# A change to a kernel

A Trainium2 kernel in raw Bass. Each change is traced through the code before it is run; then its result is given, and at the end why.

## The inputs

From the reference program:

~~~python
D_MODEL = 1024
BATCH = 1
SEQ = 256
DEPTH = 2
DEC_BATCH = 1
DEC_SEQ = 256
PAST_LEN = 128
GRID_W = 64
Q_BLOCK = 128
ROPE_THETA = 10000.0
EPS = 1e-6
N_HEADS_A = 8
N_KV_HEADS_A = 2
HEAD_DIM_A = 64
N_HEADS_B = 8
QK_NOPE_DIM = 64
QK_ROPE_DIM = 32
V_DIM_B = 64
Q_LORA = 256
KV_LORA = 128
WIDTH_A = N_HEADS_A * HEAD_DIM_A
WIDTH_B = N_HEADS_B * V_DIM_B
D_MIX = WIDTH_A + WIDTH_B
KV_WIDTH_A = N_KV_HEADS_A * HEAD_DIM_A
D_IN = WIDTH_A + 2 * KV_WIDTH_A + Q_LORA + KV_LORA + QK_ROPE_DIM
D_FF = 2816
CONV_W = 3
N_MOD = 6
kernel_name = "hybrid_gqa_mla_convffn_encoder"
_drawn_inputs = setup_inputs
def setup_inputs(seed: int = 0) -> dict:
    key = jax.random.key(seed)
    ks = jax.random.split(key, 24)
    f32 = jnp.float32
    def nrm(k, shape, scale):
        return jax.random.normal(k, shape, f32) * scale
    def gain(k, shape):
        return 1.0 + 0.02 * jax.random.normal(k, shape, f32)
    return {
        "x_prompt": nrm(ks[0], (BATCH, SEQ, D_MODEL), 1.0),
        "x_sample": nrm(ks[1], (DEC_BATCH, DEC_SEQ, D_MODEL), 1.0),
        "c_prompt": nrm(ks[2], (BATCH, D_MODEL), 1.0),
        "c_sample": nrm(ks[3], (DEC_BATCH, D_MODEL), 1.0),
        "w_ada": nrm(ks[4], (DEPTH, D_MODEL, N_MOD * D_MODEL), 0.02),
        "b_ada": nrm(ks[5], (DEPTH, N_MOD * D_MODEL), 0.01),
        "g_attn": gain(ks[6], (DEPTH, D_MODEL)),
        "w_in": nrm(ks[7], (DEPTH, D_MODEL, D_IN), D_MODEL ** -0.5),
        "g_q_a": gain(ks[8], (DEPTH, HEAD_DIM_A)),
        "g_k_a": gain(ks[9], (DEPTH, HEAD_DIM_A)),
        "g_cq": gain(ks[10], (DEPTH, Q_LORA)),
        "w_uq": nrm(ks[11], (DEPTH, Q_LORA, N_HEADS_B * (QK_NOPE_DIM + QK_ROPE_DIM)), Q_LORA ** -0.5),
        "g_ckv": gain(ks[12], (DEPTH, KV_LORA)),
        "w_ukv": nrm(ks[13], (DEPTH, KV_LORA, N_HEADS_B * (QK_NOPE_DIM + V_DIM_B)), KV_LORA ** -0.5),
        "g_out_a": gain(ks[14], (DEPTH, WIDTH_A)),
        "g_out_b": gain(ks[15], (DEPTH, WIDTH_B)),
        "w_o": nrm(ks[16], (DEPTH, D_MIX, D_MODEL), D_MIX ** -0.5),
        "g_ffn": gain(ks[17], (DEPTH, D_MODEL)),
        "w_up": nrm(ks[18], (DEPTH, D_MODEL, 2 * D_FF), D_MODEL ** -0.5),
        "conv_w": nrm(ks[19], (DEPTH, CONV_W, 2 * D_FF), CONV_W ** -0.5),
        "conv_b": nrm(ks[20], (DEPTH, 2 * D_FF), 0.01),
        "w_down": nrm(ks[21], (DEPTH, D_FF, D_MODEL), D_FF ** -0.5),
        "g_final": gain(ks[22], (D_MODEL,)),
    }
def setup_inputs(seed=0):
    import zlib
    import numpy as np
    out = dict(_drawn_inputs(seed))
    spreads = {}
    factors = {'g_attn': 8.0,
     'g_q_a': 8.0,
     'g_k_a': 8.0,
     'g_cq': 8.0,
     'g_ckv': 6.842,
     'g_out_a': 7.082,
     'g_out_b': 7.209,
     'g_ffn': 5.532,
     'conv_b': 8.0,
     'g_final': 2.821}
    for name, (base, spread) in spreads.items():
        noise = np.random.default_rng([zlib.crc32(name.encode()), seed]).standard_normal(out[name].shape)
        drawn = base * np.exp(spread * noise) if base else spread * noise
        out[name] = __import__('jax').numpy.asarray(drawn.astype(out[name].dtype))
    for name, factor in factors.items():
        out[name] = (out[name] * factor).astype(out[name].dtype)
    return out
~~~

## The kernel

This version passes the check below. Parts that the changes do not touch are left out, as marked.

~~~python
from contextlib import ExitStack
import concourse.bass as bass
import numpy as np
from concourse import mybir
F32 = mybir.dt.float32
F32R = mybir.dt.float32r
ALU = mybir.AluOpType
ACT = mybir.ActivationFunctionType
AX_X = mybir.AxisListType.X
P = 128
D_MODEL = 1024
DEPTH = 2
SEQ = 256
NSEQ = 2
T = NSEQ * SEQ
TT = T // P
KD = D_MODEL // P
# ... lines 18 to 21 left out
HD = 64
# ... lines 23 to 30 left out
N_MOD = 6
# ... lines 32 to 53 left out
for _n in GROUPS:
    S_UP.append(_at)
    S_DOWN.append(_at + 2 * _n)
    _at += 2 * _n + KD
SLOTS = _at
def width(n):
    s = n % SLOTS
    if KD // 2 <= s < KD:
        return 2 * CHUNKS[1][1]
    if s == S_UQ + 1:
        return SLOT // 2
    return GROUPS[-1] * P if s >= S_DOWN[-1] else SLOT
assert sum(GROUPS) == FT
PC_GATTN = 0
PC_GFFN = PC_GATTN + KD
PC_GOUT = PC_GFFN + KD
PC_GCQ = PC_GOUT + KD
PC_GCKV = PC_GCQ + 2
PC_BADA = PC_GCKV + 1
PC_CW = PC_BADA + N_MOD * KD
PC_CB = PC_CW + 3 * 2 * FT
NPC = PC_CB + 2 * FT
SHIFT_A, SCALE_A, GATE_A, SHIFT_F, SCALE_F, GATE_F = range(N_MOD)
PAIRS = [("a", s, (p, p + 4)) for s in range(NSEQ) for p in range(4)]
PAIRS += [("b", s, (h, h + 1)) for s in range(NSEQ) for h in range(0, HEADS, 2)]
NP = len(PAIRS)
NA = NP // 2
def pair_tile(j):
    group, _, heads = PAIRS[j]
    return heads[0] if group == "a" else KD // 2 + heads[0] // 2
UQ_NOPE = HEADS // 2
UQ_TILES = UQ_NOPE + HEADS // 4
QR_BLOCKS = [(c, x, u) for c in range(2) for x in range(2) for u in range(2)]
N_EVENTS = 3 * KD // 2
SUM_BANK = (6, 6, 4)
GROUP_COLUMNS = (slice(0, T), slice(0, SEQ), slice(SEQ, T))
S_BANK, PT_BANK, QT_BANK, O_BANK = (0, 2), 4, 6, 7
Y_BANKS = ((0, 1), (3, 2))
QK_BLOCKS = [(0, 0, 8), (1, 8, 2)]
ORDER = [(0, SCALE_A), (0, SCALE_F), (0, GATE_A), (0, SHIFT_F), (0, GATE_F),
         (1, SHIFT_A), (1, SCALE_A), (1, GATE_A), (1, SCALE_F), (1, SHIFT_F), (1, GATE_F)]
READY = [(0, SCALE_A), (0, GATE_A), (0, SHIFT_F), (0, SCALE_F)] + ORDER[4:]
ADA_NUMBER = {v: n for n, v in enumerate(READY)}
ADA_RING = 4
# ... lines 98 to 104 stand in the diff
    if n in STREAMED:
        return K_PE + KD * STREAMED.index(n) + j
    i = DVE_SLOTS.index((n, j))
    return i if i < K_PE else i + N_PE
PC_FIRST = PC_BADA + 2 * KD
HALVED = (4, 5, 6, 7, 8, 10)
def ada_half(n, q):
    return (n + q // 4) % 2
TAIL = KD - 4
N_UPD = TAIL + 2 * (KD - TAIL)
def ada_plan():
    plan = [(("first", k), k // KD, 1) for k in range(KD - 3, KD)]
    plan += [(("in", 1), 6, 2), (("in", 3), S_UQ, 1)]
    plan += [(("stream", i), S_WO - 1, 1) for i in range(N_PE)]
    plan += [(("att", 0), S_WO - 1, 1), (("wo", 0), S_WO, 1)]
    ups = [[1, 1, 1, 2, 1, 1, 1, 1], [1, 2, 1, 2, 1, 2, 1, 1], [2, 2, 1, 1, 0, 0]]
    downs = [[0, 1, 1, 1, 1, 1, 1, 2], [0, 1, 1, 1, 1, 1, 1, 2], [0] * 8]
    for g in range(len(GROUPS)):
        plan += [(("up", g, i), S_UP[g] + 2 * i, n) for i, n in enumerate(ups[g])]
        plan += [(("down", g, m), S_DOWN[g] + m, n) for m, n in enumerate(downs[g])]
    plan = [((0,) + key, at, n) for key, at, n in plan]
    plan += [((1, "in", n), SLOTS + at, takes) for n, at, takes in ((0, 4, 2), (1, 6, 2), (3, S_UQ, 1))]
    plan += [((1, "wo", 0), SLOTS + S_WO, 1)]
    plan += [((1, "up", 0, i), SLOTS + S_UP[0] + 2 * i, 1) for i in range(GROUPS[0])]
    return plan
ADA_PLAN = ada_plan()
ADA_TAKES = {key: n for key, _, n in ADA_PLAN}
ADA_SLOT_AT = [0] * KD + [at for _, at, n in ADA_PLAN for _ in range(n)]
N_ADA = KD * len(ORDER)
assert len(ADA_SLOT_AT) == N_ADA, len(ADA_SLOT_AT)
AHEAD = 2 * RING
def behind(k):
    at = ADA_SLOT_AT[k - ADA_RING]
    if k < KD + ADA_RING:
        return (-1, -1, RING + 1, RING + 2)[k - KD]
    attention = at - at % SLOTS + S_WO - 1
    return min(at + AHEAD, attention + RING + 1) if at <= attention else at + AHEAD
ADA_BEHIND = [behind(k) for k in range(KD, N_ADA)]
ADA_BEHIND = [max(ADA_BEHIND[:k + 1]) for k in range(len(ADA_BEHIND))]
assert ADA_BEHIND[-1] < DEPTH * SLOTS
def plan_banks(L, count):
    use = {}
    def take(key, bank):
        use[key] = (bank, count[bank])
# ... lines 149 to 183 left out
def encoder_kernel(nc, x_t, c_t, c_wide, w_slots, first_slots, ada_slots, params, g_qk, g_fin, tables, q_table, ident_d, y_t):
    ctx = ExitStack()
    with ctx:
        base = [16512]
        def sem(name):
            return ctx.enter_context(nc.semaphore(name))
# ... lines 190 to 206 left out
        c_all = put("c_all", [P, NSEQ, SLOT])
# ... lines 208 to 215 left out
        mod = put("mod", [P, DEPTH, N_MOD, KD, NSEQ])
        cact = put("cact", [P, KD, NSEQ])
# ... lines 218 to 221 left out
        ident = put("ident", [P, P])
# ... lines 223 to 230 left out
        sel_t = put("sel_t", [P, NSEQ])
        part = put("part", [P, 2, KD, NSEQ])
        unread = put("unread", [P, 6 * DEPTH + 1])
        assert base[0] <= nc.sbuf_usable_end, base[0]
        qn = put("qn", [P, HEADS // 2, T], at=at_h)
        qr = put("qr", [P, HEADS // 2, T], at=at_h + 8192)
        kr_t = put("kr_t", [P, T], at=at_h + 16384)
        nmx = put("nmx", [P, NP, 4], at=at_h + 18432)
        rsum = put("rsum", [P, NP, 4], at=at_h + 18688)
        rinv = put("rinv", [P, NP, 4], at=at_h + 18944)
        q_t4 = put("q_t4", [P, 4, SEQ], at=at_h + 20480)
        kn = put("kn", [P, HEADS // 2, T], at=at_h + 24576)
        ga_hi = put("ga_hi", [P, KD // 2, T], F32R, at=at_proj)
        ga_lo = put("ga_lo", [P, KD // 2, T], F32R, at=at_proj + 8192)
        vb = put("vb", [P, TT, HEADS, HD], at=at_act)
        at_att = at_act + 8192
        ct_hi = put("ct_hi", [P, 2, T], F32R, at=at_att)
        ct_lo = put("ct_lo", [P, 2, T], F32R, at=at_att + 4096)
        ct_kv = put("ct_kv", [P, TT, D_IN], F32R, at=at_proj)
        spare_hi = put("spare_hi", [P, SPARE, SLOT], F32R, at=at_att)
        spare_lo = put("spare_lo", [P, SPARE, SLOT], F32R, at=at_att + 8192)
        prob = put("prob", [P, 2, 4, SEQ], at=at_att)
        prob_t = put("prob_t", [P, 2, 2, 2, SEQ], at=at_att + 8192)
        q_t = put("q_t", [P, 2, SEQ], at=at_att + 16384)
        ka_t = put("ka_t", [P, T], at=at_att + 18432)
        ssq_b = put("ssq_b", [P, T], at=at_att + 18432)
        kr_pad = put("kr_pad", [P, TT, 4, ROT], at=at_att + 20480)
        kr_cos = put("kr_cos", [P, TT, ROT], at=at_att + 22528)
        kr_tmp = put("kr_tmp", [P, TT, ROT], at=at_att + 23040)
        o_sq = put("o_sq", [P, 2, SEQ], at=at_att + 22528)
        first_raw = put("first_raw", [P, KD, SLOT], at=at_act)
        xn = put("xn", [P, 4, T], at=at_o)
        first_prod = put("first_prod", [P, SLOT], at=at_o + 8192)
        xg = put("xg", [P, KD, SEQ], at=at_o)
        y_tok = put("y_tok", [P, 2, D_MODEL], at=at_h)
        sq_x = put("sq_x", [P, 2, T], at=at_o + 10240)
        junk = put("junk", [P, 512], at=at_o)
        sq0 = put("sq0", [P, KD, T], at=at_proj)
        sq_qk = put("sq_qk", [P, TT, HEADS * HD], at=at_o)
        rope_tmp = put("rope_tmp", [P, TT, HEADS * HD], at=at_o + 8192)
        q_rot = put("q_rot", [P, 2, 2, T], at=at_o + 8192)
        att_prod = put("att_prod", [P, D_MODEL], at=at_o + 8192)
        sq_k = proj[:, :, C_V:C_V + P]
        c_pad = ada_prod[:, 0:KD * 32].rearrange("p (k c) -> p k c", k=KD)
        sel = sel_t[:]
        scale_bias = part[:, 1].rearrange("p k s -> p (k s)")[:, 0:KD]
# ... lines 277 to 284 stand in the diff
        ps = ctx.enter_context(nc.psum_tensor("ps", [P, 8, 512], F32))
        def qk_stat(r, h0, nh):
            return st_qk[:, r, :].rearrange("p (t h) -> p t h", t=TT)[:, :, h0:h0 + nh]
        cos_a = tab[:, 0, 0:2 * HD].rearrange("p (e d) -> p e d", e=2)
        sin_a = tab[:, 1, 0:2 * HD].rearrange("p (e d) -> p e d", e=2)
        def latent(part, i):
            if i == 2:
                return ct_kv[:, :, part * P:part * P + P]
            return (ct_hi, ct_lo)[part][:, i, :].rearrange("p (t c) -> p t c", t=TT)
        def latent_bank(i):
            return ps[:, LAT_BANK[i], :].rearrange("p (t c) -> p t c", t=TT)
        def cg(L):
            return cg_sg[:, L, 0]
        def sg_t(L):
            return cg_sg[:, L, 1]
        cos_b = tab[:, 0, 2 * HD:].rearrange("p (e d) -> p e d", e=2)
        sin_b = tab[:, 1, 2 * HD:].rearrange("p (e d) -> p e d", e=2)
        c_landed = sem("c_landed")
        first_landed = [sem(f"first_landed{k}") for k in range(KD)]
        columns_full = sem("columns_full")
        columns_taken = sem("columns_taken")
        vector_full = sem("vector_full")
        vector_done = sem("vector_done")
        scale_bias_ready = sem("scale_bias_ready")
        par_first_landed = sem("par_first_landed")
        par_landed = sem("par_landed")
        x_landed = [sem(f"x_landed{q}") for q in range(KD // 2)]
        sq0_ready = sem("sq0_ready")
        sq0_summed = sem("sq0_summed")
        sums0_full = sem("sums0_full")
        c_exp_ready = sem("c_exp_ready")
        c_wide_landed = sem("c_wide_landed")
        ident_landed = sem("ident_landed")
        loaded = sem("loaded")
        tables_landed = sem("tables_landed")
        tables_ready = sem("tables_ready")
        raw_landed = [sem(f"raw_landed{j}") for j in range(RING)]
        raw_free = sem("raw_free")
        first_half_hi = sem("first_half_hi")
        first_half_done = sem("first_half_done")
        last_half_done = sem("last_half_done")
        scale_ready = sem("scale_ready")
        hi_done = sem("hi_done")
        split_done = sem("split_done")
        quarter_done = sem("quarter_done")
        slot_free = sem("slot_free")
        ada_landed = [sem(f"ada_landed{j}") for j in range(4)]
        ada_used = sem("ada_used")
        ada_streamed = sem("ada_streamed")
# ... lines 334 to 339 stand in the diff
        free = [sem(f"bank_free{b}") for b in range(8)]
        const_ready = sem("const_ready")
        ssum_ready = sem("ssum_ready")
        sums_full = sem("sums_full")
        roots_full = sem("roots_full")
        rstd_ready = sem("rstd_ready")
        root_ready = sem("root_ready")
        xn_ready = sem("xn_ready")
        h_hi_ready = sem("h_hi_ready")
        h_ready = sem("h_ready")
        sq_q = sem("sq_q")
        lat_sq = sem("lat_sq")
        lat_ready = sem("lat_ready")
        ct_hi_ready = sem("ct_hi_ready")
        ct_ready = sem("ct_ready")
        qk_sq = sem("qk_sq")
        qk_ms = sem("qk_ms")
        qk_root = sem("qk_root")
        qk_ready = sem("qk_ready")
        kr_ready = sem("kr_ready")
        q_table_landed = sem("q_table_landed")
        krt_ready = sem("krt_ready")
        ka_ready = sem("ka_ready")
        qt_ready = sem("qt_ready")
        q_rot_ready = sem("q_rot_ready")
        qr_landed = sem("qr_landed")
        max_ready = sem("max_ready")
        exp_ready = sem("exp_ready")
        va_ready = sem("va_ready")
        qt_full = sem("qt_full")
        s_full = sem("s_full")
        pt_full = sem("pt_full")
        o_full = sem("o_full")
        o_done = sem("o_done")
        pt_ready = sem("pt_ready")
        rows_scaled = sem("rows_scaled")
        o_summed = sem("o_summed")
        last_sq = sem("last_sq")
        group_sum = sem("group_sum")
        group_root = sem("group_root")
        on_ready = sem("on_ready")
        on_hi_ready = sem("on_hi_ready")
        ot_ready = sem("ot_ready")
        x_upd = sem("x_upd")
# ... lines 384 to 400 left out
        def wait_full(eng, L, key, plus=0):
            eng.wait_ge(full[bank(key)], n_use(L, key) + 1 + plus)
        def wait_free(eng, L, key, plus=0):
# ... lines 404 to 406 left out
        def event(e):
            if e < KD // 2:
                return e, slice(0, T), ga_hi[:, e, :], ga_lo[:, e, :]
            s, p = divmod(e - KD // 2, KD // 2)
# ... lines 411 to 502 left out
        def _(pool):
# ... lines 504 to 558 left out
            for L in range(DEPTH):
# ... lines 560 to 579 left out
                if L == 0:
# ... lines 581 to 583 left out
                    nc.gpsimd.tensor_copy(c_pad[:, :, 0:NSEQ], cact[:])
# ... lines 585 to 588 left out
                def add_squares(j):
# ... lines 590 to 595 left out
                    else:
                        nc.gpsimd.tensor_tensor(o_sq[:, 0, :], o_t[:, k, c], o_t[:, k, c], ALU.mult)
                        nc.gpsimd.drain()
                        nc.gpsimd.tensor_tensor(total, total, o_sq[:, 0, :], ALU.add)
# ... lines 600 to 621 left out
        def _(pe):
            mm = nc.tensor.matmul
# ... lines 624 to 627 left out
            def product(out, stat, mov, first, last, release=0):
                hh = mm(out, stat[0], mov[0], start=first, stop=False)
                hl = mm(out, stat[0], mov[1], start=False, stop=False)
# ... lines 631 to 634 left out
                return mm(out, stat[1], mov[0], start=False, stop=last)
            def norm_sums(n, s):
                pe.wait_ge(ssum_ready, 2 * (n - 1) + s + 1)
                for t in range(2):
                    last = mm(ps[:, 6 + s, SEQ + t:SEQ + t + 1], ssum[:, (2 * s + t) * P:(2 * s + t + 1) * P], ones[:, 0:1],
                              start=True, stop=True)
                last.then_inc(sums_full, 1)
            def norm_roots(n, s):
                pe.wait_ge(rstd_ready, 2 * (n - 1) + s + 1)
                for t in range(2):
                    last = mm(ps[:, 6 + s, t * P:t * P + P], rstd[:, 2 * s + t:2 * s + t + 1].broadcast_to([P, P]), ident[:],
# ... lines 646 to 656 left out
            def latent_transposes(L, i):
                wait_free(pe, L, ("lat", i))
                for t in range(TT):
                    last = nc.tensor.transpose(ps[:, LAT_BANK[i], t * P:t * P + P], proj[:, t, i * P:i * P + P], ident[:])
# ... lines 661 to 708 left out
            def keep_warm(n, b):
                for _ in range(n):
                    mm(ps[:, b, P:2 * P], ones[:], ones[:], start=True, stop=True)
            pe.wait_ge(const_ready, 1)
            keep_warm(13, 5)
            def columns(j):
# ... lines 715 to 719 left out
                for r in range(2):
                    raw = first_raw[:, j, :] if r == 0 else ada_raw[:, j % 4, :]
                    for g in range(4):
                        last = mm(ps[32 * g:32 * g + 32, b, 0:2 * P], c_pad[:, 4 * r + g, :], raw[:, g * 2 * P:(g + 1) * 2 * P],
                                  start=r == 0, stop=r == 1)
                last.then_inc(columns_full, 1)
            def column_sums(j):
                b = 4 + j % 2
                pe.wait_ge(columns_taken, j + 1)
                for f in range(2):
                    at = 2 * P + f * NSEQ
                    last = mm(ps[:, b, at:at + NSEQ], part_sb(j)[:, f * P:f * P + P], sel, start=True, stop=True)
                last.then_inc(vector_full, 1)
            def x_sums(q):
                pe.wait_ge(sq0_summed, q + 1)
                for g in range(4):
                    last = mm(ps[32 * g:32 * g + 32, 6, 0:T], ones[:, 0:32], sq0[:, 2 * q, :], start=q == 0,
# ... lines 737 to 748 left out
            for L in range(DEPTH):
# ... lines 750 to 778 left out
                for s in range(NSEQ if L > 0 else 0):
# ... lines 780 to 821 left out
                def key_transposes():
                    wait_free(pe, L, "kat")
                    pe.wait_ge(qk_ready, len(QK_BLOCKS) * (L + 1))
                    for t in range(TT):
                        last = nc.tensor.transpose(ps[:, bank("kat"), t * P:t * P + P], proj[:, t, C_K:C_K + P], ident[:])
# ... lines 827 to 829 left out
                    for t in range(TT):
                        last = nc.tensor.transpose(ps[:, bank("krt"), t * P:t * P + P],
                                                   kr_pad[:, t].rearrange("p r d -> p (r d)"), ident[:])
                    last.then_inc(full[bank("krt")], 1)
                def fill(j):
                    pe.wait_ge(qt_ready, NA * L + j)
# ... lines 836 to 840 left out
                    for r in range(FILLS[L]):
                        _, s, heads = PAIRS[j + r]
                        for q in range(2):
                            last = nc.tensor.transpose(ps[:, QT_BANK, r * SEQ + q * P:r * SEQ + q * P + P],
                                                       proj[:, 2 * s + q, C_Q + heads[0] * P:C_Q + heads[0] * P + P], ident[:])
# ... lines 846 to 878 left out
                def scores(j):
                    group, s, heads = PAIRS[j]
                    c = slice(s * SEQ, (s + 1) * SEQ)
                    if group == "a":
                        pe.wait_ge(qt_ready, NA * L + j + 1)
# ... lines 884 to 893 left out
                    if j == NA:
                        pe.wait_ge(krt_ready, L + 1)
                        pe.wait_ge(qr_landed, 16 * len(QR_BLOCKS) * (L + 1))
                    for q in range(2):
# ... lines 898 to 903 left out
                        for n, (st, mv) in enumerate(parts):
                            for u in range(2):
                                r = slice(64 * u, 64 * u + 64)
                                last = mm(ps[:, S_BANK[j % 2] + u, q * SEQ:(q + 1) * SEQ], st[r], mv[r], start=n == 0,
                                          stop=n == len(parts) - 1)
                    last.then_inc(s_full, 1)
                def prob_transposes(j):
# ... lines 911 to 915 left out
                    for u in range(2):
                        for q in range(2):
                            for k in range(2):
                                last = nc.tensor.transpose(ps[:, PT_BANK + u, k * SEQ + q * P:k * SEQ + q * P + P],
                                                           prob[:, j % 2, 2 * u + q, k * P:k * P + P], ident[:])
                                if j == 0 and u + q + k == 0:
                                    last.then_inc(slot_free, 1)
                    last.then_inc(pt_full, 1)
                def outputs(j):
                    group, s, heads = PAIRS[j]
                    if j == 0:
                        pe.wait_ge(va_ready, 2 * L + 2)
                        pe.wait_ge(free[O_BANK], n_use(L, ("key", 3)) + 1)
                    pe.wait_ge(o_done, NP * L + j)
                    if L == 0 and j < 4 * len(STREAMED):
                        stream_select(j)
                    pe.wait_ge(pt_ready, NP * L + j + 1)
                    for k in range(2):
                        for u in range(2):
                            v = va[:, 2 * s + k, u, :] if group == "a" else vb[:, 2 * s + k, heads[u], :]
                            last = mm(ps[64 * u:64 * u + 64, O_BANK, 0:SEQ], v, prob_t[:, j % 2, u, k, :],
                                      start=(k == 0), stop=(k == 1))
                    last.then_inc(o_full, 1)
                def group_sums(n):
                    pe.wait_ge(o_summed, (NP - 1) * L + (NA, NA + 4, NP - 1)[n])
                    if n == 0:
                        pe.wait_ge(qt_ready, NA * (L + 1))
                        pe.wait_ge(part_taken, 4 * len(STREAMED))
                    elif n == 1:
                        pe.wait_ge(on_ready, N_EVENTS * L + KD // 2)
                    else:
                        pe.wait_ge(last_sq, L + 1)
                    total = ssum if n == 0 else ssq_b
                    movs = [total[:, GROUP_COLUMNS[n]]] + ([o_sq[:, 1, :]] if n == 2 else [])
                    for i, mov in enumerate(movs):
                        for g in range(4):
                            last = mm(sum_view(n)[32 * g:32 * g + 32, :], ones[:, 0:32], mov, start=i == 0, stop=i == len(movs) - 1)
                    last.then_inc(group_sum, 1)
                def stream_products(h):
                    if h == 0:
                        pe.wait_ge(c_padded, 2)
                    if h + 2 < NA:
                        pe.wait_ge(qt_ready, h + 3)
                    pe.wait_ge(part_taken, h)
                    for r in range(2):
                        k = K_PE + 2 * h + r
                        pe.wait_ge(ada_landed[k % 4], 16 * (k // 4 + 1))
                        for g in range(4):
                            last = mm(ps[32 * g:32 * g + 32, QT_BANK, 0:SEQ], c_pad[:, 4 * r + g, :],
                                      ada_raw[:, k % 4, g * SEQ:(g + 1) * SEQ], start=r == 0, stop=r == 1)
# ... lines 966 to 975 stand in the diff
                for i in range(NP + 3):
                    if i < NP:
                        scores(i)
                    if i + 1 < NA and (i + 1) % FILLS[L] == 0:
                        fill(i + 1)
                    if i == 0:
                        expand_values(2)
                        expand_values(3)
                        expand_keys(0)
                    if i == 1:
                        expand_keys(1)
                        expand_keys(2)
                    if i == 2:
                        expand_keys(3)
                    if i == NP:
                        out_part(L, 0, (0,))
                    if i == NP + 1:
                        out_part(L, 0, (1,))
                        group_sums(1)
                    if 0 <= i - 2 < NP:
                        prob_transposes(i - 2)
                    if 0 <= i - 3:
                        outputs(i - 3) if i < NP + 2 else None
                    if L == 0 and 0 <= i - 1 < 4 * len(STREAMED):
                        stream_products(i - 1)
                    if i == NA + 3:
                        group_sums(0)
                out_part(L, 0, (2, 3))
                outputs(NP - 1)
                out_part(L, 1, range(KD // 2))
                group_sums(2)
                out_part(L, 2, range(KD // 2))
                out_part(L, 3, range(KD // 2))
                for m in range(TAIL):
                    out_part(L, m, range(KD // 2, KD), int(m > 0))
                norm_tail(2 * L + 1, lambda m, s, release: half_out(L, m, s, release))
                for g, n in enumerate(GROUPS):
                    peeled = 0
                    if g == 0:
                        peeled = 1
                        def up_part(s, i, half, k, release):
                            c = slice(s * SEQ, (s + 1) * SEQ)
                            key = ("up", 0, i, half)
                            j = (L * SLOTS + S_UP[0] + 2 * i + half) % RING
# ... lines 1020 to 1066 left out
            def token_tiles(k):
                pe.wait_ge(xg_ready, k + 1)
                for t in range(2):
                    last = nc.tensor.transpose(ps[:, Y_BANKS[t][k // 4], k % 4 * P:k % 4 * P + P], xg[:, k, t * P:t * P + P], ident[:])
# ... lines 1071 to 1077 left out
            for t in range(2):
                mm(ps[:, 7, SEQ + t:SEQ + t + 1], ssum[:, (2 + t) * P:(3 + t) * P], ones[:, 0:1], start=True, stop=False)
                if t == 0:
                    pe.wait_ge(sq_ready, N_UPD * 2 * DEPTH)
                last = mm(ps[:, 7, SEQ + t:SEQ + t + 1], sq_x[:, (N_UPD - 1) % 2, (2 + t) * P:(3 + t) * P], ones[:, 0:1],
# ... lines 1083 to 1086 left out
        def _(act):
# ... lines 1088 to 1097 left out
            def make_h(n, s, k0, k1):
                L, half = divmod(n, 2)
# ... lines 1100 to 1103 left out
                for k in range(k0, k1):
                    act.wait_ge(xn_ready, 16 * n + 8 * s + k + 1)
                    A(h_hi[:, k, c], xn[:, k % 4, c], ACT.Identity, bias=mod[:, L, sh, k, s:s + 1]).then_inc(h_hi_ready, 1)
            def square(n, e):
# ... lines 1108 to 1111 left out
                if e >= TAIL:
                    s, m = divmod(e - TAIL, KD - TAIL)
# ... lines 1114 to 1174 left out
            act.dma_start(ident[:], ident_d).then_inc(ident_landed, 16)
# ... lines 1176 to 1183 left out
            def take_columns(j):
                act.wait_ge(columns_full, j + 1)
                nc.scalar.copy(part_sb(j), ps[:, 4 + j % 2, 0:2 * P]).then_inc(columns_taken, 1)
            def take_vectors(j):
                at = 2 * P
                act.wait_ge(vector_full, j + 1)
                A(mod[:, 0, SCALE_A, j, :], ps[:, 4 + j % 2, at + NSEQ:at + 2 * NSEQ], ACT.Identity,
                  bias=scale_bias[:, j:j + 1], scale=par[:, 0, PC_GATTN + j:PC_GATTN + j + 1]).then_inc(scale_ready, 1)
                A(mod[:, 0, SHIFT_A, j, :], ps[:, 4 + j % 2, at:at + NSEQ], ACT.Identity,
# ... lines 1193 to 1195 left out
            def first_hi(k):
                for s in range(NSEQ):
                    c = slice(s * SEQ, (s + 1) * SEQ)
                    act.wait_ge(xn_ready, 2 * k + s + 1)
                    A(h_hi[:, k, c], xn[:, k % 4, c], ACT.Identity,
                      bias=mod[:, 0, SHIFT_A, k, s:s + 1]).then_inc(h_hi_ready, 1)
# ... lines 1202 to 1240 left out
            for L in range(DEPTH):
# ... lines 1242 to 1317 left out
                def copy_outputs(j):
                    _, s, _ = PAIRS[j]
                    act.wait_ge(o_full, NP * L + j + 1)
                    nc.scalar.copy(o_t[:, pair_tile(j), s * SEQ:(s + 1) * SEQ], ps[:, O_BANK, 0:SEQ]).then_inc(o_done, 1)
                def take_part(h):
                    act.wait_ge(ada_streamed, 2 * (h + 1))
                    if h >= 3:
                        act.wait_ge(stream_full, h - 2)
                    nc.scalar.copy(part_sb(h), ps[:, QT_BANK, 0:SEQ]).then_inc(part_taken, 1)
                take_values(0)
                take_values(1)
                for i in range(NP + 2):
                    if i == 0:
                        take_values(2)
                    if i == NA + 4:
# ... lines 1333 to 1344 left out
                    if L == 0 and i != 2 and 0 <= i - 1 < 4 * len(STREAMED):
# ... lines 1346 to 1350 left out
                    if L > 0 and 0 <= i - 3 < NA:
# ... lines 1352 to 1356 left out
                    if NA + 5 <= i <= NP:
                        output_hi(L, i - NA - 5)
# ... lines 1359 to 1410 left out
        def _(dve):
# ... lines 1412 to 1420 left out
            def ada_part(n, j, s, out):
# ... lines 1422 to 1424 left out
                V.scalar_tensor_tensor(out=out[:], in0=ada_raw[:, j % 4, :], scalar=1.0, in1=c_all[:, s, :],
                                       op0=ALU.mult, op1=ALU.mult, accum_out=mod[:, L, v, j, s:s + 1])
                V.drain()
                if s == NSEQ - 1:
                    dve.sem_inc(ada_used, 1)
                    if j == KD - 1:
                        finish(L, v, mod[:, L, v, :, :])
# ... lines 1432 to 1438 left out
            def ada_slot(n, j, out=ada_prod):
                for s in range(NSEQ):
                    ada_part(n, j, s, out)
            c_half = [None]
            def silu_to_psum(half):
                for s in range(NSEQ):
# ... lines 1445 to 1447 left out
            def ada_half_slot(n, q):
# ... lines 1449 to 1453 left out
                for t in range(2):
                    for s in range(NSEQ):
# ... lines 1456 to 1461 left out
                if q == KD - 1:
                    V.tensor_tensor(mod[:, L, v, :, :], part[:, 0], part[:, 1], ALU.add)
                    V.drain()
                    finish(L, v, mod[:, L, v, :, :])
            def finish(L, v, total):
                m = mod[:, L, v, :, :]
                bias = par[:, L, PC_BADA + v * KD:PC_BADA + (v + 1) * KD]
                V.tensor_tensor(m, total, bias.rearrange("p (k o) -> p k o", o=1).broadcast_to([P, KD, NSEQ]), ALU.add)
                V.drain()
                if v in (SCALE_A, SCALE_F):
                    g0 = PC_GATTN if v == SCALE_A else PC_GFFN
                    V.tensor_scalar(m, m, 1.0, None, ALU.add)
                    V.drain()
                    V.tensor_tensor(m, m, par[:, L, g0:g0 + KD].rearrange("p (k o) -> p k o", o=1).broadcast_to(
                        [P, KD, NSEQ]), ALU.mult)
                    V.drain()
                dve.sem_inc(mod_ready, 1)
# ... lines 1479 to 1481 left out
            def scaled(n, s, k):
                L, half = divmod(n, 2)
# ... lines 1484 to 1486 left out
                V.scalar_tensor_tensor(out=xn[:, k % 4, c], in0=x[:, k, c],
                                       scalar=mod[:, L, (SCALE_A, SCALE_F)[half], k, s:s + 1],
                                       in1=ps[:, 6 + s, 0:SEQ], op0=ALU.mult, op1=ALU.mult).then_inc(xn_ready, 1)
            def residual(n, s, k):
                L, half = divmod(n, 2)
                c = slice(s * SEQ, (s + 1) * SEQ)
                dve.wait_ge(h_hi_ready, 16 * n + 8 * s + k + 1)
                V.scalar_tensor_tensor(out=h_lo[:, k, c], in0=xn[:, k % 4, c],
                                       scalar=mod[:, L, (SHIFT_A, SHIFT_F)[half], k, s:s + 1],
                                       in1=h_hi[:, k, c].bitcast(F32), op0=ALU.add, op1=ALU.subtract).then_inc(h_ready, 1)
# ... lines 1497 to 1502 left out
            def norm(n, key, half_key, gate, between):
                L = (n - 1) // 2
                def update(e):
                    s, m = divmod(e - TAIL, KD - TAIL)
# ... lines 1507 to 1574 left out
            def add_square(n, e):
# ... lines 1576 to 1580 left out
                V.tensor_tensor(ssum[:, c], ssum[:, c], sq_x[:, e % 2, c], ALU.add)
                V.drain()
                dve.sem_inc(sq_q, 1)
            def update_half(L, key, m, v, s):
                wait_full(dve, L, key)
                c = slice(s * SEQ, (s + 1) * SEQ)
                V.scalar_tensor_tensor(out=x[:, m, c], in0=ps[:, bank(key), c], scalar=mod[:, L, v, m, s:s + 1],
                                       in1=x[:, m, c], op0=ALU.mult, op1=ALU.add)
# ... lines 1589 to 1591 left out
            def update_x(L, key, k, v, plus=0, done=True):
                wait_full(dve, L, key, plus)
                for s in range(NSEQ):
                    c = slice(s * SEQ, (s + 1) * SEQ)
                    if type(k) is int:
                        xs, gate = x[:, k, c], mod[:, L, v, k, s:s + 1]
                    else:
                        xs, gate = x[:, bass.ds(k, 1), c], mod[:, L, v, bass.ds(k, 1), s]
                    V.scalar_tensor_tensor(out=xs, in0=ps[:, bank(key), c], scalar=gate, in1=xs,
                                           op0=ALU.mult, op1=ALU.add)
# ... lines 1602 to 1606 left out
            def add_x(q):
                dve.wait_ge(sq0_ready, q + 1)
                V.tensor_tensor(sq0[:, 2 * q, :], sq0[:, 2 * q, :], sq0[:, 2 * q + 1, :], ALU.add)
# ... lines 1610 to 1613 left out
            V.tensor_scalar(part[:, 0], part[:, 0], 1.0, None, ALU.add)
# ... lines 1615 to 1619 left out
            V.tensor_copy(c_pad[:, :, 0:NSEQ], cact[:])
# ... lines 1621 to 1624 left out
            V.tensor_reduce(out=sel, in_=ident[:].rearrange("p (j c) -> p c j", j=4)[:, 0:NSEQ, :], op=ALU.add, axis=AX_X)
# ... lines 1626 to 1629 left out
            V.tensor_scalar(scale_bias, par[:, 0, PC_BADA + SCALE_A * KD:PC_BADA + (SCALE_A + 1) * KD], 1.0, None, ALU.add)
# ... lines 1631 to 1637 left out
            for k in range(KD):
                dve.wait_ge(scale_ready, k + 1)
                for s in range(NSEQ):
# ... lines 1641 to 1643 left out
                    V.scalar_tensor_tensor(out=xn[:, k % 4, c], in0=x[:, k, c], scalar=mod[:, 0, SCALE_A, k, s:s + 1],
                                           in1=ps[:, 6, c], op0=ALU.mult, op1=ALU.mult).then_inc(xn_ready, 1)
                for s in range(NSEQ):
                    c = slice(s * SEQ, (s + 1) * SEQ)
                    dve.wait_ge(h_hi_ready, 2 * k + s + 1)
                    V.scalar_tensor_tensor(out=h_lo[:, k, c], in0=xn[:, k % 4, c], scalar=mod[:, 0, SHIFT_A, k, s:s + 1],
                                           in1=h_hi[:, k, c].bitcast(F32), op0=ALU.add,
                                           op1=ALU.subtract).then_inc(h_ready, 1)
                if k == KD - 3:
                    dve.wait_ge(c_all_ready, NSEQ)
# ... lines 1654 to 1656 left out
            for L in range(DEPTH):
# ... lines 1658 to 1670 left out
                def rotate(b):
# ... lines 1672 to 1687 left out
                    V.tensor_reduce(out=qk_stat(0, h0, nh),
                                    in_=(sq_qk[:] if b == 0 else sq_k).rearrange("p t (h d) -> p t h d", d=HD),
                                    op=ALU.add, axis=AX_X)
                    V.drain()
                    dve.sem_inc(qk_ms, 1)
                    for t in range(TT):
                        V.tensor_tensor(head_tile(b, t), head_tile(b, t), rope_tmp[:, t, 0:nh * HD], ALU.add)
# ... lines 1695 to 1728 left out
                    V.tensor_tensor(kr_cos[:, e::2, :], kr[:, e::2, :], cos_b[:, e:e + 1, :].broadcast_to([P, 2, ROT]),
                                    ALU.mult)
                V.drain()
                for t in range(TT):
                    dve.sem_inc(free[4 + t], 1)
                def twice(ap):
                    return ap.rearrange("p t (o d) -> p t o d", o=1).broadcast_to([P, TT, 2, ap.shape[-1]])
                V.tensor_tensor(kr_pad[:, :, 0::2, :], twice(kr_cos[:]), twice(kr_tmp[:]), ALU.add)
                for f in range(2):
                    V.tensor_tensor(kr_pad[:, :, 1::2, f * ROT // 2:(f + 1) * ROT // 2], twice(rot_view(kr_cos[:], 1 - f)),
                                    twice(rot_view(kr_tmp[:], 1 - f)), ALU.add)
                V.drain()
                dve.sem_inc(kr_ready, 1)
                ada_at(L, ("in", 2))
                for i in range(2):
                    latent_lo(i)
                rotate(1)
                scale_heads(1)
                for b in range(2):
                    dve.sem_inc(free[b], 1)
                ada_at(L, ("in", 3))
                latent_lo(2)
                if L == 0:
                    dve.wait_ge(q_table_landed, 16)
                def halves(ap):
                    return ap.rearrange("p (s t) -> p s t", s=NSEQ)
                def take_fill(j):
                    n = FILLS[L]
                    dve.wait_ge(qt_full, NA * L + j + n)
                    if j >= 2 * n:
                        dve.wait_ge(s_full, NP * L + j - n)
                    if L == 0:
                        V.tensor_copy(q_t[:, j % 2, :], ps[:, QT_BANK, 0:SEQ])
                    else:
                        V.tensor_copy(q_t4[:, j % 4:j % 4 + 2, :].rearrange("p r c -> p (r c)"), ps[:, QT_BANK, 0:T])
                    V.drain()
                    dve.sem_inc(qt_ready, n)
                take_fill(0)
                for a in range(HEADS // 4):
                    key = ("uq", UQ_NOPE + a)
                    wait_full(dve, L, key)
                    for c in range(2):
                        V.tensor_tensor(halves(q_rot[:, c, a, :]), halves(ps[:, bank(key), :]),
                                        tq[:, c:c + 1, :].broadcast_to([P, NSEQ, SEQ]), ALU.mult)
# ... lines 1773 to 1782 stand in the diff
                    V.tensor_reduce(out=nmx[:, j, :], in_=ps[:, b:b + 2, :].rearrange("p u (q k) -> p (u q) k", q=2),
                                    op=ALU.max, axis=AX_X, negate=True).then_inc(max_ready, 1)
                def take_values(t):
                    key = ("val", t)
                    wait_full(dve, L, key)
                    V.tensor_copy(vb[:, t].rearrange("p h d -> p (h d)"), ps[:, bank(key), :])
                    V.drain()
                    dve.sem_inc(free[bank(key)], 1)
                def take_keys(p):
                    key = ("key", p)
                    wait_full(dve, L, key)
                    V.tensor_copy(kn[:, p, :], ps[:, bank(key), :])
                    V.drain()
                    dve.sem_inc(free[bank(key)], 1)
                def scale_rows(j):
                    dve.wait_ge(exp_ready, 4 * (NP * L + j + 1))
                    V.reciprocal(rinv[:, j, :], rsum[:, j, :])
                    V.drain()
                    V.tensor_tensor(prob[:, j % 2], prob[:, j % 2],
                                    rinv[:, j, :].rearrange("p (c o) -> p c o", o=1).broadcast_to([P, 4, SEQ]),
                                    ALU.mult).then_inc(rows_scaled, 1)
                def take_outputs(j):
                    _, s, _ = PAIRS[j]
                    k, c = pair_tile(j), slice(s * SEQ, (s + 1) * SEQ)
                    o = ps[:, O_BANK, 0:SEQ]
# ... lines 1808 to 1815 stand in the diff
                for i in range(NP + 1):
                    if i < NP:
                        maxima(i)
                    if i + 1 < NA and (i + 1) % FILLS[L] == 0:
                        take_fill(i + 1)
                    if i == 0:
                        take_values(3)
                    if i == 0 and L > 0:
                        take_keys(0)
                    if i == 1 and L == 0:
                        take_keys(1)
                    if i >= 1:
# ... lines 1828 to 1833 stand in the diff
                        n, j = DVE_SLOTS[taken[0]]
                        dve.wait_ge(qr_landed, 16 * len(QR_BLOCKS))
                        ada_part(n, j, i - NA, att_prod)
                        taken[0] += ADA_TAKES[(L, "att", 0)] * (i - NA + 1) // NSEQ
                    if NA + 4 <= i < NP:
                        output_scaled(L, i - NA - 4)
                    if i == NP - 2:
                        output_lo(L, 0)
                    if i == NP - 1:
                        output_lo(L, 1)
                    if i == NP:
                        output_lo(L, 2)
                        output_lo(L, 3)
                take_outputs(NP - 2)
                for e in range(KD // 2, KD):
                    output_scaled(L, e)
                take_outputs(NP - 1)
                for e in range(KD // 2, KD):
                    output_lo(L, e)
                for e in range(KD, N_EVENTS):
                    output_scaled(L, e)
                for e in range(KD, N_EVENTS):
                    output_lo(L, e)
                V.memset(ssum[:], 0.0)
                V.drain()
                norm(2 * L + 1, lambda m: ("wo", m), lambda i: ("wo_half", i), GATE_A, lambda m: ada_at(L, ("wo", m)))
                c_half[0] = None
                for g, n in enumerate(GROUPS):
                    first = sum(GROUPS[:g])
                    def tile(i, quad):
                        e = i % 2
                        at = 4 * quad + (first + i)
                        for half in range(2):
                            key = ("up", g, i, half)
                            b = bank(key)
                            dve.wait_ge(mid_tap, 8 * quad + (2 * (L * FT + first + i) + half + 1))
                            for tap, (dst, src) in ((0, (1, 0)), (2, (0, 1))):
                                u3 = u_sb[:, e, half, :].rearrange("p (s t) -> p s t", s=2)
                                p3 = ps[:, b, :].rearrange("p (s t) -> p s t", s=2)
                                V.scalar_tensor_tensor(
                                    out=u3[:, :, dst:dst + SEQ - 1], in0=p3[:, :, src:src + SEQ - 1],
                                    scalar=par[:, L, bass.ds(at + (PC_CW + tap * 2 * FT + half * FT), 1)],
                                    in1=u3[:, :, dst:dst + SEQ - 1], op0=ALU.mult, op1=ALU.add)
                                V.drain()
                            dve.sem_inc(free[b], 1)
# ... lines 1879 to 1899 left out
def _tables():
    out = []
    for d in (HD, ROT):
# ... lines 1903 to 1908 left out
        axis = 2 if d == HD else 1
        cos = np.stack([c, c], axis).reshape(2, P, d).transpose(1, 0, 2).reshape(P, 2 * d)
        sin = np.stack([-s, s], axis).reshape(2, P, d).transpose(1, 0, 2).reshape(P, 2 * d)
# ... lines 1912 to 1920 left out
def _pack(inp):
# ... lines 1922 to 1925 left out
    c_t = cs.reshape(NSEQ, KD, P).transpose(2, 1, 0)
# ... lines 1927 to 1937 left out
    for n in STREAMED:
# ... lines 1939 to 1956 left out
        at = S_IN + S_CHUNK[c]
# ... lines 1958 to 1983 left out
    ins = {
        "x_t": x_t, "c_t": c_t, "c_wide": np.broadcast_to(cs, (P, NSEQ, D_MODEL)), "w_slots": slots.reshape(DEPTH * SLOTS, P, SLOT),
        "first_slots": first_tiles[0], "ada_slots": ada,
        "params": np.concatenate(par, -1), "g_qk": np.broadcast_to(gqk, (P, *gqk.shape)),
        "g_fin": _columns(f["g_final"], KD), "tables": _tables(), "q_table": _query_table(), "ident": np.eye(P, dtype=np.float32),
    }
    return {k: np.ascontiguousarray(v) for k, v in ins.items()}
def kernel(**inputs):
# ... lines 1992 to 1996 left out
    y = nc.dram_tensor("y_t", (P, NSEQ, KD, SEQ), F32, kind="ExternalOutput").ap()
# ... lines 1998 to 2003 left out
~~~

## The check

Each version is built for the chip and then run in the instruction-level simulator with its race detector on. The run must end, and the outputs must be finite and agree with the reference within bounds. A version can fail by a data race, a semaphore race, a deadlock, NaN or inf, wrong values, a read of memory that it has not written, or a refusal by the build. The simulator fills memory that was never written with NaN and refuses most reads of bytes that still belong to an earlier tile.

## Change 1, to the kernel above

~~~diff
--- before.py
+++ after.py
@@ -98,7 +98,6 @@
 STREAMED = (2, 3)
 FILLS = (1, 2)
 N_PE = KD * len(STREAMED)
-STREAM_ENDS = [4 * a + 3 for a in range(len(STREAMED))]
 DVE_SLOTS = [(n, j) for n in range(len(ORDER)) if n not in STREAMED for j in range(KD)]
 K_PE = 2 * KD - 2
 def stream(n, j):
@@ -277,8 +276,6 @@
         def part_sb(h):
             at = KD * 32 + h % 3 * SEQ
             return ada_prod[:, at:at + SEQ]
-        def stream_sums(a):
-            return ps[:, O_BANK, SEQ + a * KD * NSEQ:SEQ + (a + 1) * KD * NSEQ]
         u_sb = put("u_sb", [P, 2, 2, T], at=at_proj)
         sil = put("sil", [P, 2, T], at=at_proj + 8192)
         af = put("af", [P, 2, T], at=at_proj + 12288)
@@ -334,6 +331,7 @@
         c_padded = sem("c_padded")
         part_taken = sem("part_taken")
         stream_full = sem("stream_full")
+        stream_taken = sem("stream_taken")
         mod_ready = sem("mod_ready")
         c_all_ready = sem("c_all_ready")
         full = [sem(f"bank_full{b}") for b in range(8)]
@@ -966,10 +964,11 @@
                         last.then_inc(ada_streamed, 1)
                 def stream_select(h):
                     pe.wait_ge(part_taken, h + 1)
+                    if h > 0:
+                        pe.wait_ge(stream_taken, h)
                     for f in range(2):
-                        at = h % 4 * 2 * NSEQ + f * NSEQ
-                        last = mm(stream_sums(h // 4)[:, at:at + NSEQ], part_sb(h)[:, f * P:f * P + P], sel, start=True,
-                                  stop=True)
+                        last = nc.tensor.transpose(ps[:, O_BANK, SEQ + f * P:SEQ + f * P + P], part_sb(h)[:, f * P:f * P + P],
+                                                   ident[:])
                     last.then_inc(stream_full, 1)
                 expand_values(0)
                 expand_values(1)
@@ -1773,10 +1772,17 @@
                     V.drain()
                     dve.sem_inc(free[bank(key)], 1)
                     dve.sem_inc(q_rot_ready, 1)
-                def take_stream(a):
-                    dve.wait_ge(stream_full, 4 * (a + 1))
+                def take_stream(h):
+                    a, at = divmod(2 * h, KD)
                     L, v = ORDER[STREAMED[a]]
-                    finish(L, v, stream_sums(a).rearrange("p (k s) -> p k s", s=NSEQ))
+                    dve.wait_ge(stream_full, h + 1)
+                    V.tensor_reduce(out=mod[:, L, v, at:at + 2, :],
+                                    in_=ps[:, O_BANK, SEQ:2 * SEQ].rearrange("p (f g c) -> p f c g", f=2, g=4)[:, :, 0:NSEQ, :],
+                                    op=ALU.add, axis=AX_X)
+                    V.drain()
+                    dve.sem_inc(stream_taken, 1)
+                    if at + 2 == KD:
+                        finish(L, v, mod[:, L, v, :, :])
                 def maxima(j):
                     b = S_BANK[j % 2]
                     dve.wait_ge(s_full, NP * L + j + 1)
@@ -1808,8 +1814,8 @@
                     dve.wait_ge(o_full, NP * L + j + 1)
                     V.tensor_copy(o_t[:, k, c], o)
                     V.drain()
-                    if L == 0 and j in STREAM_ENDS:
-                        take_stream(STREAM_ENDS.index(j))
+                    if L == 0 and j + 1 < NA:
+                        take_stream(j + 1)
                     dve.sem_inc(o_done, 1)
                     if j == NP - 1:
                         V.tensor_tensor(o_sq[:, 1, :], o_t[:, k, c], o_t[:, k, c], ALU.mult).then_inc(last_sq, 1)
@@ -1828,6 +1834,7 @@
                         scale_rows(i - 1)
                     if i == 2 and L == 0:
                         take_keys(3)
+                        take_stream(0)
                     if i >= 3 and (L == 0 or i - 3 >= NA):
                         take_outputs(i - 3)
                     if L == 0 and NA <= i < NA + NSEQ:
~~~

### Trace

1. Hunks in order.
   - `STREAM_ENDS` goes.
   - `stream_sums(a)` goes; it viewed bank 7 columns 256+16a to 271+16a.
   - Semaphore `stream_taken` is added.
   - `stream_select(h)` now waits `stream_taken >= h` for h > 0, then does two 128×128 transposes of `part_sb(h)` into bank 7 columns 256–511, then increments `stream_full`.
   - `take_stream(h)` now runs per h: it waits `stream_full >= h + 1`, reduces bank 7 into `mod[:, L, v, at:at + 2, :]`, increments `stream_taken`, and calls `finish` when `at + 2 == KD`.
   - `take_outputs(j)` calls `take_stream(j + 1)` for L == 0 and j + 1 < 8, before `dve.sem_inc(o_done, 1)`.
   - The DVE loop calls `take_stream(0)` at i == 2, L == 0.

2. Arithmetic of the new sum. The old stationary/moving pair gave out[m, s] = Σ_p part[p, m]·sel[p, s]. `sel` reduces `ident` over `(j c)` with j=4, so sel[p, s] is 1 where p % 32 == s. The sum is over g of part[32g+s, m]. The new transpose leaves part[p, m] at partition m, column 256 + 128f + p. The view `"p (f g c) -> p f c g"` with f=2, g=4 gives c=32 and p = 32g + c. Slicing c to 0:2 and reducing g yields [P, 2, 2], the same four-term sum. The values agree.

3. Destination indices. The old column was `h % 4 * 4 + f * 2`, hence k = 2(h % 4) + f. New: h=0 gives a=0, at=0; h=3 gives a=0, at=6, and 6+2 = 8 triggers `finish`; h=4 gives a=1, at=0; h=7 gives a=1, at=6. Two `finish` calls happen, as formerly. `finish` then adds the bias in place from `mod`, after `V.drain()`. Every one of the eight k is written before it.

4. Legality. The transpose is fp32 SBUF to fp32 PSUM, 128 columns, and the two fill columns 256–511, which stay within the 2 KiB bank. The reduce has one PSUM input and an SBUF output; the Trainium skill's PSUM page allows VectorE one PSUM tensor input. Nothing is refused here on the printed lines.

5. Does a transpose spoil an accumulation open in bank 7? The Trainium skill's PSUM page says a first matmul clears bits over the whole bank in its quadrants. `stream_select(j)` stands before the k loop of `outputs(j)`, whose k == 0 matmuls have `start` set, and both k finish in that call. No group is open across a transpose, so the suspicion closes.

6. Bank 7 at first use. `expand_keys(3)` fills it at PE i=2, and DVE frees it in `take_keys(3)`. `outputs(0)` waits `free[O_BANK]` before `stream_select(0)`. On DVE, `take_stream(0)` follows `take_keys(3)`, so it does not block that release.

7. Part slots. `part_sb` has three slots, h % 3. `take_part(3)` waits `stream_full >= 1`, that is, slot 0 has been transposed. That reuse still holds.

8. Trip h = 0 of the handshake. DVE at i=2 stops in `take_stream(0)` for `stream_full >= 1`. PE supplies this at its i=3 in `outputs(0)`, after `scores(3)`, `fill(4)` and `prob_transposes(1)`. `scores(3)` needs `qt_ready >= 4`, and `take_fill(3)` runs on DVE earlier at i=2. `prob_transposes(1)` presumably follows `scale_rows(1)`, also earlier in DVE i=2. Other waits of `fill` and the place where ACT calls `take_part(1)` are left out; whether ACT needs `maxima(3)` first cannot be read. This trip is left open as a possible stall.

9. Still on h = 0: is the reduce kept apart from `outputs(0)`? After `stream_select(0)` PE waits only `pt_ready >= 1` and then writes bank 7 columns 0–255. `stream_taken` is awaited only in `stream_select(1)`. So DVE's read of columns 256–511 and PE's writes share a bank and all quadrants with no order between them. The Trainium skill's PSUM page counts disjoint columns of one bank × quadrant as a collision when they coincide. The overlap depends on timing, so this is a possible fault and not a certain one.

10. Trip h = 1, assuming trip 0 gets through. PE finishes `outputs(0)` and `o_full` becomes 1. DVE at i=3 enters `take_outputs(0)`: `dve.wait_ge(o_full, NP * L + j + 1)` with value 1 passes, the copy and drain run, then `if L == 0 and j + 1 < NA` holds with 1 < 8 and `take_stream(1)` is called. It waits `stream_full >= 2`.

11. Who raises `stream_full` to 2? `stream_select(1)`, called within `outputs(1)`. The lines there in order are `pe.wait_ge(o_done, NP * L + j)`, that is `o_done >= 1`, and only afterwards `stream_select(j)`. The diff does not touch `outputs`, so the wait stays in front.

12. Who raises `o_done` to 1? In layer 0 it is `dve.sem_inc(o_done, 1)` in `take_outputs(0)`, which stands after the `take_stream(1)` call. Could ACT raise it? `copy_outputs` increments it too, but the printed loops give ACT's branch as `if L > 0 and 0 <= i - 3 < NA`, while DVE takes all outputs when `L == 0`. An ACT copy in layer 0 would count its output twice.

13. Cycle: DVE holds in `take_stream(1)` for `stream_full` 2; PE holds in `outputs(1)` for `o_done` 1; each increment lies behind the other's wait on its own in-order queue. Previously `take_stream(0)` inside `take_outputs(3)` waited for `stream_full >= 4`, which `outputs(3)` had already issued before its `o_full`, so no such cycle existed. The new call asks for the next select, one ahead.

14. Later trips would repeat it: in `take_outputs(6)`, `take_stream(7)` wants `stream_full` 8 while `outputs(7)` wants `o_done` 7. The `stream_taken >= h` wait is not the obstacle: `take_stream(0)` gives 1 before `stream_select(1)` needs 1. Layer 1 is not reached.

15. Weighing. The sums, indices and operand rules hold. The bank 7 overlap of step 9 comes slightly earlier in time but depends on timing and touches disjoint bytes. The cycle of step 13 occurs on every schedule as soon as output 0 is copied. The forecast is a deadlock between PE and DVE in layer 0's second output, with a bank conflict as the lesser alternative.

Verdict before the run: it deadlocks (chance of passing: 3 in 100).

### Result

The version failed with a data race.

~~~text
PsumBankConflict: PSUM bank conflict (core 0): DVE READ(ps) and the earlier PE WRITE(ps) both use PSUM bank 7, partitions 0-31, and nothing orders them: the earlier instruction is PE instruction #551 and engine DVE is only synchronized with PE instructions through #548.
Prior Instruction I-2241 :  PE Matmult out=[dt.float32@ps_set+3584:[[4096, 64], [1, 256]]] in=[dt.float32@prob_t_99_set+256:[[2048, 128], [1, 256]], dt.float32@va_77_set+128:[[512, 128], [1, 64]]] start_tensor_calc=False stop_tensor_calc=True tile_size=(128, 64) tile_position=(0, 0) 
Current Instruction I-9212 : DVE TensorReduce wait:S[stream_full]>=1 out=[dt.float32@mod_65_set+32:[[192, 128], [1, 4]]] in=[dt.float32@ps_set+3840:[[4096, 128], [128, 2], [1, 2], [32, 4]]] op=AluOpType.add axis=AxisListType.X 
~~~

## Trying a fix

Step 9 found it: `take_stream(0)`, the `TensorReduce` I-9212 after `stream_full`>=1, reads bank 7 while PE #551 of `outputs(0)` writes it; DVE knows PE only through #548. Step 13's cycle remains. Reading slice `j` between `o_full` and `o_done` cures both without another wait.

~~~diff
--- before.py
+++ after.py
@@ -1815,6 +1815,6 @@
                     V.tensor_copy(o_t[:, k, c], o)
                     V.drain()
-                    if L == 0 and j + 1 < NA:
-                        take_stream(j + 1)
+                    if L == 0 and j < NA:
+                        take_stream(j)
                     dve.sem_inc(o_done, 1)
                     if j == NP - 1:
@@ -1835,5 +1835,4 @@
                     if i == 2 and L == 0:
                         take_keys(3)
-                        take_stream(0)
                     if i >= 3 and (L == 0 or i - 3 >= NA):
                         take_outputs(i - 3)
~~~

`o_full` orders each reduce after the matmuls of `outputs(j)`, and `o_done` holds the next transposes back until it has finished. `start` clears bits, not the stored columns 256 to 511. `stream_full` is already raised when DVE waits, so step 13's cycle goes. The eight takes are kept, with `finish` at outputs 3 and 7 as before the change. What remains is a likely small risk from a left-out wait or an untested numerical slip. Chance of passing: 93 in 100.

The patched version passed the check.

The run confirms that the patched order satisfies the check; the patched version was not run on a chip. The patch cures the fault, and no other printed place needs mending. It gives up the early read of slice 0 and any reduce running beside the matmuls of `outputs(j)`. The wait on `stream_taken` is kept, though `o_done` already implies it. The removal of step 13's cycle was not tested alone.

## Why change 1 failed

The Trainium skill's PSUM page sets the rule: two engines need an order per bank and quadrant, whatever the columns. Before the change, `take_stream(a)` ran after the `o_full` wait and before `o_done`, which gave that order on both sides.

A run on the chip could go wrong too: by that page, a TensorE write and a VectorE read that coincide raise `PSUM_COLLISION` and the read mostly returns wrong data.

The trace in hindsight. Step 9 found the right pair, but called it "a possible fault and not a certain one", and step 15 put it behind the deadlock. The assumption was that the conflict needs an overlap in time. The check asks only whether something orders the two accesses. The printed reduce does not raise `pt_ready`, and `stream_taken` is first awaited in `stream_select(1)`, so the printed lines gave the pair no order, one trip before the cycle. The lines that raise `pt_ready` are left out; the message shows that they give none either. Step 15's "disjoint bytes" was no mitigation under the bank rule.

Step 8's open stall is settled by the message: the reduce of h = 0 was reached.

The cycle of steps 10 to 13 stands in the failing version's code, but no run reached it. The patched version lacks it, since `take_stream(j)` asks only for the select that precedes `o_full` of j.

To carry over. When a change adds a VectorE read of a PSUM bank that TensorE keeps writing, check for each TensorE write to the same bank and quadrant, whatever the columns, that either the read waits for an increment that shows the write complete (one on a trailing nop does not by itself) or the write waits for the read; rank an unordered pair met earlier above a later deadlock.
